# A change to a kernel

A Trainium2 kernel in Tile for eight cores. Each change is traced through the code before it is run; then its result is given, and at the end why.

## The inputs

From the reference program:

~~~python
D_MODEL = 1024
BATCH = 1
SEQ = 512
DEPTH = 2
CHUNK = 64
Q_BLOCK = 128
NORM_EPS = 1e-6
ROPE_THETA = 500000.0
A_HEADS = 8
A_KV_HEADS = 2
A_HEAD_DIM = 64
IDX_HEADS = 4
IDX_DIM = 64
TOPK_MAX = 256
ROT_DIM = A_HEAD_DIM // 4
B_HEADS = 8
B_HEAD_DIM = 64
B_LEFT_CHUNKS = 8
B_MAX_REL = 128
C_HEADS = 4
C_HEAD_DIM = 128
C_CONV = 4
A_WIDTH = A_HEADS * A_HEAD_DIM
A_KV_WIDTH = A_KV_HEADS * A_HEAD_DIM
B_WIDTH = B_HEADS * B_HEAD_DIM
C_WIDTH = C_HEADS * C_HEAD_DIM
BRANCH_WIDTH = 512
N_BRANCH = 3
IN_SPLITS = (A_WIDTH, A_KV_WIDTH, A_KV_WIDTH, IDX_HEADS * IDX_DIM, IDX_DIM, IDX_HEADS, A_WIDTH,
             B_WIDTH, B_WIDTH, B_WIDTH, B_WIDTH,
             C_WIDTH, C_WIDTH, C_WIDTH, C_HEADS, C_HEADS, C_WIDTH, C_WIDTH,
             N_BRANCH * D_MODEL)
IN_WIDTH = sum(IN_SPLITS)
kernel_name = 'hybrid_dsa_chunkattn_mlstm_block'
_drawn_inputs = setup_float32
def setup_float32(seed: int = 0) -> dict:
    key = jax.random.key(0)
    ks = jax.random.split(key, 13)
    f32 = jnp.float32
    x = jax.random.normal(ks[0], (BATCH, SEQ, D_MODEL), f32)
    norm_g = 1.0 + 0.01 * jax.random.normal(ks[1], (DEPTH, D_MODEL), f32)
    w_in = jax.random.normal(ks[2], (DEPTH, D_MODEL, IN_WIDTH), f32) * D_MODEL ** -0.5
    b_in = 0.01 * jax.random.normal(ks[3], (DEPTH, IN_WIDTH), f32)
    f_bias = jax.random.uniform(ks[4], (DEPTH, C_HEADS), f32, 3.0, 6.0)
    conv_w = jax.random.normal(ks[5], (DEPTH, C_CONV, 2 * C_WIDTH), f32) * C_CONV ** -0.5
    conv_b = 0.01 * jax.random.normal(ks[6], (DEPTH, 2 * C_WIDTH), f32)
    rel_bias = 0.1 * jax.random.normal(ks[7], (DEPTH, B_HEADS, 2 * B_MAX_REL + 1), f32)
    c_norm_w = 1.0 + 0.01 * jax.random.normal(ks[8], (DEPTH, C_WIDTH), f32)
    w_branch = jax.random.normal(ks[9], (DEPTH, N_BRANCH, BRANCH_WIDTH, D_MODEL), f32) * BRANCH_WIDTH ** -0.5
    w_out = jax.random.normal(ks[10], (DEPTH, D_MODEL, D_MODEL), f32) * D_MODEL ** -0.5
    final_g = 1.0 + 0.01 * jax.random.normal(ks[11], (D_MODEL,), f32)
    return {'x': x, 'norm_g': norm_g, 'w_in': w_in, 'b_in': b_in, 'f_bias': f_bias, 'conv_w': conv_w,
            'conv_b': conv_b, 'rel_bias': rel_bias, 'c_norm_w': c_norm_w, 'w_branch': w_branch,
            'w_out': w_out, 'final_g': final_g}
def setup_float32(seed=0):
    import zlib
    import numpy as np
    out = dict(_drawn_inputs(seed))
    spreads = {}
    factors = {'norm_g': 4.762, 'conv_b': 8.0, 'rel_bias': 8.0, 'c_norm_w': 8.0, 'final_g': 5.656}
    for name, (base, spread) in spreads.items():
        noise = np.random.default_rng([zlib.crc32(name.encode()), seed]).standard_normal(out[name].shape)
        drawn = base * np.exp(spread * noise) if base else spread * noise
        out[name] = __import__('jax').numpy.asarray(drawn.astype(out[name].dtype))
    for name, factor in factors.items():
        out[name] = (out[name] * factor).astype(out[name].dtype)
    return out
def setup_inputs():
    return {k: jnp.asarray(v).astype(jnp.bfloat16) for k, v in setup_float32(0).items()}
~~~

## The kernel

This version passes the check below. Parts that the changes do not touch are left out, as marked.

~~~python
import numpy as np
from concourse import mybir
import concourse.bass as bass
from concourse.kernels.custom_comms.mesh import tile_mesh_allgather_device, tile_mesh_alltoall_device
G8 = [list(range(8))]
ALL = ("core_a", "core_b", "hbm")
BF = mybir.dt.bfloat16
F16 = mybir.dt.float16
F32 = mybir.dt.float32
ALU = mybir.AluOpType
ACT = mybir.ActivationFunctionType
AX = mybir.AxisListType
EPS = 1e-6
NEG = -1e30
# ... lines 15 to 21 left out
def _consts():
    half = 8
    inv = 1.0 / (500000.0 ** (np.arange(half, dtype=np.float32) * np.float32(2.0) / np.float32(16)))
    ang = np.arange(512, dtype=np.float32)[:, None] * inv[None, :].astype(np.float32)
    cos, sin = np.cos(ang).T.astype(np.float32), np.sin(ang).T.astype(np.float32)
    ch = np.ones((64, 512), np.float32)
    sh = np.zeros((64, 512), np.float32)
    ch[0:8] = cos; ch[8:16] = cos
    sh[0:8] = sin; sh[8:16] = sin
    cosq = np.concatenate([ch, np.ones((64, 512), np.float32)], 0)
    sinq = np.concatenate([sh, np.zeros((64, 512), np.float32)], 0)
    rot = np.zeros((128, 128), np.float32)
    for o in (0, 64):
        for i in range(8):
            rot[o + i + 8, o + i] = -1.0
            rot[o + i, o + i + 8] = 1.0
    ident = np.eye(128, dtype=np.float32)
    antid = ident[::-1].copy()
    k = np.arange(128)
    upper = (k[:, None] <= k[None, :]).astype(np.float32)
    ones = np.ones((128, 128), np.float32)
    pair = ((k[:, None] % 64) == (k[None, :] % 64)).astype(np.float32)
    packed = np.concatenate([cosq, sinq, pair, ident, antid, upper, ones, rot], 1)
    ci = np.stack([np.concatenate([ch, ch], 0)[:, 64 * c:64 * c + 64] for c in range(8)])
    si = np.stack([np.concatenate([sh, sh], 0)[:, 64 * c:64 * c + 64] for c in range(8)])
    own = np.concatenate([ci, si], 2)
    bm = np.zeros((2, 128, 4, 256), np.float32)
    for hf in range(2):
# ... lines 50 to 56 stand in the diff
    import ml_dtypes
    b16 = ml_dtypes.bfloat16
    return packed, own, bm.reshape(2, 128, 1024).astype(b16), adm.astype(b16)
def kernel(tc, ins, outs):
    nc = tc.nc
    out = outs[0]
    packed, own, bmv, admv = _consts()
    c_packed = nc.inline_tensor(packed, name="cpacked")
    c_own = nc.inline_tensor(own, name="cown")
    c_bm = nc.inline_tensor(bmv, name="cbm")
    c_adm = nc.inline_tensor(admv, name="cadm")
    pid = nc.partition_id()
    kvh = pid // 4
    hc = pid // 2
    half = pid % 2
    V, S, P, T = nc.vector, nc.scalar, nc.gpsimd, nc.tensor
    with tc.sbuf_pool(name="cst", bufs=1) as cp, tc.sbuf_pool(name="wt", bufs=2) as wp, \
            tc.sbuf_pool(name="wb", bufs=1) as wbp, tc.sbuf_pool(name="wk", bufs=1) as sp, \
            tc.sbuf_pool(name="wk2", bufs=2) as sp2, tc.psum_pool(name="ps", bufs=8) as pp:
        def bank(dtype=F32, shape=(128, 512)):
            return pp.tile(list(shape), dtype, name="ps", tag="ps")
        BRW = 1948
        SP = mybir.EngineType.SP
        xb = sp.tile([128, 512], BF, name="xb", tag="xbob")
        nc.sync.dma_start(out=xb[0:64, :], in_=ins["x"][0, :, 0:512])
        nc.scalar.dma_start(out=xb[64:128, :], in_=ins["x"][0, :, 512:1024])
        GN0 = wp.tile([128, 512], BF, name="GN")
# ... lines 84 to 87 left out
        PK = cp.tile([128, 512], F32, name="PK")
        PKE = cp.tile([128, 256], F32, name="PKE")
        nc.sync.dma_start(out=PKE[:], in_=c_packed[:, 1024:1280])
        nc.scalar.dma_start(out=PK[:], in_=c_packed[:, 1280:1792])
        PAIR, ID32 = [PKE[:, 128 * i:128 + 128 * i] for i in range(2)]
        ANT, UPP, ONE32, ROT = [PK[:, 128 * i:128 + 128 * i] for i in range(4)]
        ONEB = cp.tile([128, 128], BF, name="ONEB")
        V.memset(ONEB[:], 1.0)
        MH = cp.tile([128, 1], F32, name="MH")
        V.memset(MH[:], -0.5)
        ZER = cp.tile([128, 1], F32, name="ZER")
        V.memset(ZER[:], 0.0)
        BR = cp.tile([128, BRW], BF, name="BR")
        P.memset(BR[:], 0.0)
        YCS = cp.tile([128, 8, 64], F16, name="YCS")
        P.memset(YCS[:], 0.0)
        ISH = cp.tile([64, 2, 128], BF, name="ISH")
        P.memset(ISH[:], 0.0)
        OWN = cp.tile([128, 128], F32, name="OWN")
        ADM = cp.tile([64, 512], BF, name="ADM")
        CS = cp.tile([16, 1024], F32, name="CS")
        COSQ, SINQ = CS[:, 0:512], CS[:, 512:1024]
        BM = cp.tile([128, 1024], BF, name="BM")
# ... lines 111 to 116 stand in the diff
            D = nc.sync.dma_start
            D(out=ADM[:], in_=c_adm[bass.ds(pid, 1), :, :].rearrange("o p f -> (o p) f"))
            D(out=BM[:], in_=c_bm[bass.ds(half, 1), :, :].rearrange("o p f -> (o p) f"))
            P.tensor_copy(out=ID16[:], in_=ID32)
            P.tensor_copy(out=ANTB[:], in_=ANT)
            for a in range(2):
                P.tensor_copy(out=ISH[:, a, 64 * a:64 * a + 64], in_=ID32[0:64, 0:64])
        def gate(dst, src):
            S.copy(out=dst, in_=src)
        def load_a(l, W):
            w = ins["w_in"][l]
            b = ins["b_in"][l]
            D = nc.sync.dma_start
            if l:
                W["GN"] = wp.tile([128, 512], BF, name="GN")
                load_gn(W["GN"], ins["norm_g"][l], nc.sync)
            else:
                W["GN"] = GN0
            WI = wp.tile([128, 8, 388], BF, name="WI", bufs=1)
# ... lines 136 to 141 left out
            WQ = wp.tile([128, 8, 384], BF, name="WQ", bufs=1)
            WV = wp.tile([128, 8, 258], BF, name="WV", bufs=1)
            WC = wp.tile([128, 8, 512], BF, name="WC", bufs=1)
            WG = wp.tile([128, 8, 384], BF, name="WG", bufs=1)
            FB = wp.tile([128, 1], BF, name="FB")
            CV = wp.tile([128, 12], BF, name="CV")
            RB = wp.tile([1, 257], BF, name="RB")
            CN = wp.tile([128, 128], BF, name="CN")
            W.update(WI=WI, WQ=WQ, WV=WV, WC=WC, WG=WG, FB=FB, CV=CV, RB=RB, CN=CN)
# ... lines 151 to 194 left out
        def load_tail(l, W):
            D = nc.sync.dma_start
            WAB = wbp.tile([128, 8, 1024], BF, name="WAB")
            WCB = wbp.tile([128, 4, 1024], BF, name="WCB")
# ... lines 199 to 213 left out
        def rstd_of(x):
# ... lines 215 to 217 left out
            ps = bank()
            T.matmul(ps[:, 0:1], PAIR, ss[:], start=True, stop=True)
            ms = sp2.tile([128, 1], F32, name="ms")
            V.tensor_scalar(out=ms[:], in0=ps[:, 0:1], scalar1=1.0 / 1024, scalar2=EPS, op0=ALU.mult, op1=ALU.add)
            rs = sp2.tile([128, 1], F32, name="rs")
            P.tensor_tensor(out=rs[:], in0=ms[:], in1=MH[:], op=ALU.pow)
            return rs
        def norm_T(x, GN, hl_n):
            rs = rstd_of(x)
            h = sp.tile([128, 512], F32, name="h32", tag="TA")
            V.scalar_tensor_tensor(out=h[:], in0=x, scalar=rs[:], in1=GN[:], op0=ALU.mult, op1=ALU.mult)
            ps = bank()
            for b in range(4):
                T.transpose(ps[:, 128 * b:128 * b + 128], h[:, 128 * b:128 * b + 128], ID32)
            hown = sp.tile([128, 4, 2, 128], F16, name="hown")
            psv = ps[:].rearrange("p (b f) -> p b f", b=4)
            S.copy(out=hown[:, :, 0, :], in_=psv)
            V.tensor_tensor(out=hown[:, :, 1, :], in0=psv, in1=hown[:, :, 0, :], op=ALU.subtract)
            hT = [sp.tile([128, 8, 2, 128], F16, name=f"hT{b}") for b in range(4)]
            dst = [t[:] if hl_n == 2 else t[:, :, 0, :] for t in hT]
            src = [hown[:, b] if hl_n == 2 else hown[:, b, 0] for b in range(4)]
            pat = "R p h f -> S p R h f" if hl_n == 2 else "R p f -> S p R f"
            with tc.collective(replica_groups=G8, shared_outs=dst, sems=4, stream="h") as cc:
                inc = [cc.remote_dma_broadcast_einops(dst[b], src[b], remote_sem=cc.sems[b], repeat=pat) for b in range(4)]
                for b in range(4):
                    cc.wait_inc(cc.sems[b], inc[b], acquire=[dst[b]])
            return hown, hT
        cur = []
        def stage(n):
            if cur:
                cur.pop().__exit__(None, None, None)
            if n:
                c = nc.named_scope(n)
                c.__enter__()
                cur.append(c)
        def layer(l, W, Wn, x_cur, rest, tail):
            NHL = 2 if l == 0 else 1
# ... lines 255 to 261 stand in the diff
                return hT[b][:, R:R + n, hl, 64 * e:64 * e + 64] if n > 1 else hT[b][:, R, hl, 64 * e:64 * e + 64]
            stage("idx")
            psi = bank()
            for g in (2, 0, 1):
                for i, (b, e, hl) in enumerate(KO):
                    T.matmul(psi[:, 64 * g:64 * g + 64], W["WI"][:, 4 * e + b, 128 * g:128 * g + 128],
                             hown[:, b, hl, 64 * e:64 * e + 64], start=i == 0, stop=False)
                T.matmul(psi[:, 64 * g:64 * g + 64], BR[:, 1176 + 128 * g:1304 + 128 * g], ONEB[:, 0:64], start=False, stop=True)
            for i, (b, e, hl) in enumerate(KO):
                T.matmul(psi[0:64, 192:196], hown[:, b, hl, 64 * e:64 * e + 64], W["WI"][:, 4 * e + b, 384:388],
                         start=i == 0, stop=False)
            T.matmul(psi[0:64, 192:196], ONEB[:, 0:64], BR[:, 1560:1564], start=False, stop=True)
            xi = sp.tile([128, 3, 64], F32, name="xi")
            S.copy(out=xi[:], in_=psi[:, 0:192].rearrange("p (g t) -> p g t", g=3))
            iw = sp.tile([64, 4], F32, name="iw")
            S.mul(out=iw[:], in_=psi[0:64, 192:196], mul=1.0 / 16)
            psr = bank()
            T.matmul(psr[:, 0:192], ROT, xi[:].rearrange("p g t -> p (g t)"), start=True, stop=True)
            xr = sp.tile([128, 3, 64], F32, name="xr")
            xs = sp.tile([128, 3, 64], F32, name="xs")
            V.tensor_tensor(out=xr[:], in0=xi[:], in1=COSI.unsqueeze(1).to_broadcast([128, 3, 64]), op=ALU.mult)
            V.tensor_tensor(out=xs[:], in0=psr[:, 0:192].rearrange("p (g t) -> p g t", g=3),
                            in1=SINI.unsqueeze(1).to_broadcast([128, 3, 64]), op=ALU.mult)
            V.tensor_tensor(out=xr[:], in0=xr[:], in1=xs[:], op=ALU.add)
            ikT = sp.tile([128, 8, 64], F32, name="ikT")
            tile_mesh_allgather_device(tc, ikT[:], xr[:, 2, :], "R p f -> S p R f", replica_groups=G8, stream="k")
            if l == 0:
                gate(W["WV"][0:1, 0, 0:1], hT[0][0:1, 0, 0, 0:1])
                rest(0)
                gate(W["WC"][0:1, 0, 0:1], ikT[0:1, 0, 0:1])
                rest(1)
            else:
                gate(W["WCB"][0:1, 0, 0:1], ikT[0:1, 0, 0:1])
                for i in range(5):
                    tail(i)
            stage("colb")
            psb = bank()
# ... lines 299 to 306 left out
            BV = sp2.tile([128, 16], F32, name="BV")
            BVH = sp2.tile([128, 16], F32, name="BVH")
# ... lines 309 to 313 left out
            x32s, qk = [], [None, None]
# ... lines 315 to 335 left out
            VT = sp.tile([128, 4, 260], F16, name="VT")
            P.memset(VT[:, :, 256:257], 1.0)
            IF = sp.tile([128, 4, 2], F32, name="IF")
            def vproj(j):
# ... lines 340 to 346 left out
                S.copy(out=VT[:, j, 0:256], in_=ps[:, 0:256])
                S.copy(out=IF[:, j, :], in_=ps[:, 256:258])
            sc = sp.tile([64, 512], F32, name="sc")
            def score(h):
                stage("score")
                o = 64 * (h % 2)
                psl = bank()
                T.matmul(psl[0:64, :], xr[o:o + 64, h // 2, :], ikT[o:o + 64].rearrange("p r t -> p (r t)"), start=True, stop=True)
                if h == 0:
                    V.tensor_scalar(out=sc[:], in0=psl[0:64, :], scalar1=0.0, scalar2=iw[:, 0:1], op0=ALU.max, op1=ALU.mult)
                    V.tensor_tensor(out=sc[:], in0=sc[:], in1=ADM[:], op=ALU.add)
                else:
                    rl = sp2.tile([128, 512], F32, name="rl", tag="th")
                    S.activation(out=rl[0:64], in_=psl[0:64, :], func=ACT.Relu)
                    V.scalar_tensor_tensor(out=sc[:], in0=rl[0:64], scalar=iw[:, h:h + 1], in1=sc[:], op0=ALU.mult, op1=ALU.add)
            MK = sp.tile([64, 8, 512], BF, name="MK", tag="MK")
            def topk():
                wk_ = sp.tile([64, 512], F32, name="wk_")
                for r in range(16):
                    stage("topk")
                    m8 = sp2.tile([64, 8], F32, name="m8")
                    src = sc if r == 0 else wk_
                    V.max(out=m8[:], in_=src[:])
                    V.match_replace(out=wk_[:], in_to_replace=m8[:], in_values=src[:], imm_value=-3e38)
                    if r < 15:
                        yield
                stage("topk")
                msk = sp.tile([64, 512], BF, name="msk")
                V.tensor_scalar(out=wk_[:], in0=wk_[:], scalar1=-2e38, scalar2=NEG, op0=ALU.is_gt, op1=ALU.mult)
                V.tensor_tensor(out=msk[:], in0=wk_[:], in1=ADM[:], op=ALU.min)
                tile_mesh_allgather_device(tc, MK[:], msk[:], "R p f -> S p R f", replica_groups=G8, stream="m")
                yield
            tkg = topk()
            def tk(n):
                for _ in range(n):
                    next(tkg, None)
            def need(k1, k2):
# ... lines 384 to 412 stand in the diff
            ps = proj(W["WQ"], 128)
# ... lines 414 to 419 stand in the diff
            vproj(1)
            stage("qkp")
            qk_rope(1)
            vproj(2)
            vproj(3)
            need(9, 4)
            x16s = []
            def c_evac(g, ps):
                x16 = sp.tile([128, 515], F16, name=f"cx{g}")
                P.memset(x16[:, 0:3], 0.0)
                S.activation(out=x16[:, 3:515], in_=ps[:], func=ACT.Identity, bias=BC[:, 3 + g:4 + g])
                if g == 0:
                    xo = sp.tile([128, 259], F16, name="cxo")
                    P.tensor_copy(out=xo[:], in_=x16[:, bass.ds(half * 256, 259)])
                    x16 = xo
                x16s.append(x16)
            cqk = []
            def c_conv(g):
                stage("cconv")
                x16, N = x16s[g], (256, 512)[g]
                ps2 = bank()
                for kk in range(4):
                    T.matmul(ps2[:, 0:N], dgs[4 * g + kk][:], x16[:, kk:kk + N], start=kk == 0, stop=kk == 3)
                th = sp2.tile([128, 512], F32, name="th")
                S.activation(out=th[:, 0:N], in_=ps2[:, 0:N], func=ACT.Tanh, scale=0.5, bias=BVH[:, g:g + 1])
                y5 = sp2.tile([128, 512], F32, name="y5")
                S.activation(out=y5[:, 0:N], in_=ps2[:, 0:N], func=ACT.Identity, bias=BVH[:, 2 + g:3 + g],
                             scale=0.5 * (128 ** -0.5 if g == 0 else 1.0))
                r16 = sp.tile([128, 512], F16, name=f"cr{g}")
                P.tensor_tensor(out=th[:, 0:N], in0=th[:, 0:N], in1=y5[:, 0:N], op=ALU.mult)
                P.tensor_tensor(out=r16[:, 0:N], in0=th[:, 0:N], in1=y5[:, 0:N], op=ALU.add)
                cqk.append(r16)
            stage("cproj")
            ps = proj(W["WC"], 0)
            stage("cstat")
            fg = sp.tile([128, 4], F32, name="fg")
            V.tensor_scalar(out=fg[:], in0=IF[:, :, 1], scalar1=FBC[:, 0:1], scalar2=None, op0=ALU.add)
# ... lines 457 to 466 left out
            ps = proj(W["WC"], 128)
            c_evac(1, ps)
            stage("cstat")
            lf = sp.tile([128, 4], F32, name="lf")
            V.scalar_tensor_tensor(out=lf[:], in0=fg[:], scalar=0.0, in1=fa[:], op0=ALU.min, op1=ALU.subtract)
            lx = sp.tile([128, 4], F32, name="lx")
            V.memset(lx[:, 0:1], 0.0)
            V.tensor_tensor_scan(out=lx[:, 1:4], data0=ZER[:].to_broadcast([128, 3]), data1=lf[:, 0:3], initial=0.0, op0=ALU.add, op1=ALU.add)
            need(2, 3)
            c_conv(0)
            stage("cstat")
            psF = bank()
            T.matmul(psF[:, 0:4], UPP, lf[:], start=True, stop=False)
            T.matmul(psF[:, 0:4], ONE32, lx[:], start=False, stop=True)
            FC = sp.tile([128, 4], F32, name="FC")
            V.tensor_copy(out=FC[:], in_=psF[:, 0:4])
            GC = sp.tile([128, 4], F32, name="GC")
            V.tensor_tensor(out=GC[:], in0=IF[:, :, 0], in1=FC[:], op=ALU.subtract)
            DG = sp.tile([128, 4, 128], F32, name="DG", tag="TD")
            P.tensor_tensor(out=DG[:], in0=ID32.unsqueeze(1).to_broadcast([128, 4, 128]),
                            in1=GC[:].unsqueeze(2).to_broadcast([128, 4, 128]), op=ALU.mult)
            OG = sp.tile([128, 2, 128], F32, name="OG", tag="OG")
            ZG = sp.tile([128, 2, 128], F32, name="ZG")
            def oz(i2):
                stage("coz")
                ps = bank()
                for i, (b, e, hl) in enumerate(KT):
                    for a in range(2):
                        T.matmul(ps[64 * a:64 * a + 64, 0:256], hH[:, b, 2 * i2 + a, hl, 64 * e:64 * e + 64], W["WC"][:, 4 * e + b, 256:512], start=i == 0, stop=False)
                for a in range(2):
                    T.matmul(ps[64 * a:64 * a + 64, 0:256], ONEB[:, 0:64], BR[:, 920:1176], start=False, stop=True)
                th = sp2.tile([128, 256], F32, name="tho")
                S.activation(out=th[:], in_=ps[:, 0:256], func=ACT.Tanh, scale=0.5)
                S.copy(out=ZG[:, i2, :], in_=ps[:, 128:256])
                P.tensor_scalar(out=th[:], in0=th[:], scalar1=1.0, scalar2=0.5, op0=ALU.add, op1=ALU.mult)
                P.tensor_copy(out=OG[:, i2, :], in_=th[:, 0:128])
# ... lines 503 to 509 stand in the diff
            SZ = sp.tile([128, 512], F32, name="SZ")
            thz = sp2.tile([128, 512], F32, name="th")
            S.activation(out=thz[:], in_=psz[:], func=ACT.Tanh, scale=0.5, bias=BCH[:, 2:3])
            z5 = sp2.tile([128, 512], F32, name="y5")
# ... lines 514 to 537 stand in the diff
                V.scalar_tensor_tensor(out=jk[:], in0=MO[:, 128 * i:128 * i + 128], scalar=1.0, in1=ID32,
                                       op0=ALU.mult, op1=ALU.mult, accum_out=FL[:, i:i + 1])
            V.tensor_tensor(out=FL[:], in0=FL[:], in1=FO[:], op=ALU.add)
            V.tensor_scalar(out=FL[:], in0=FL[:], scalar1=-1.0, scalar2=80.0, op0=ALU.mult, op1=ALU.min)
            S.activation(out=FL[:], in_=FL[:], func=ACT.Exp)
            GDT = F32 if l == 0 else F16
            GS = sp.tile([128, 8, 192], GDT, name="GS")
            GR = sp.tile([128, 8, 192], GDT, name="GR")
            def gates():
                for s2 in range(4):
                    ps = bank()
                    for ss_ in range(2):
                        stage("gates")
                        R = 2 * s2 + ss_
                        for i, (b, e, hl) in enumerate(KT):
                            for dh in range(2):
                                T.matmul(ps[64 * dh:64 * dh + 64, 192 * ss_:192 * ss_ + 192], lhs_chunk(R, b, e, hl), W["WG"][:, 4 * e + b, 192 * dh:192 * dh + 192], start=i == 0, stop=False)
                        for dh in range(2):
                            T.matmul(ps[64 * dh:64 * dh + 64, 192 * ss_:192 * ss_ + 192], ONEB[:, 0:64], BR[:, 1564 + 192 * dh:1756 + 192 * dh], start=False, stop=True)
                        if ss_ == 1:
                            S.activation(out=GS[:, 2 * s2:2 * s2 + 2, :].rearrange("p s f -> p (s f)"), in_=ps[:, 0:384], func=ACT.Tanh, scale=0.5)
                            if s2 == 3:
                                tile_mesh_alltoall_device(tc, GR[:], GS[:], replica_groups=G8, stream="g")
                        yield
            gg = gates()
            def gt(n=1):
                for _ in range(n):
                    next(gg, None)
            gt(4)
            stage("catt")
            PC = sp.tile([128, 4, 256], F16, name="PC")
            for jj in range(2):
                ps = bank()
                for a in range(2):
                    j = 2 * jj + a
                    T.matmul(ps[:, 256 * a:256 * a + 256], cqk[1][:, 128 * j:128 * j + 128], cqk[0][:, 0:256], start=True, stop=True)
                V.tensor_tensor(out=PC[:, 2 * jj:2 * jj + 2, :], in0=ps[:].rearrange("p (a f) -> p a f", a=2),
                                in1=EW[:, 2 * jj:2 * jj + 2, :], op=ALU.mult)
# ... lines 576 to 729 stand in the diff
                    T.transpose(psM[:, 128 * b:128 * b + 128], mg[:, 128 * b:128 * b + 128], ID32)
            mT = sp.tile([128, 4, NHL, 128], F16, name="mT", tag="MB")
            psMv = psM[:].rearrange("p (b f) -> p b f", b=4)
            S.mul(out=mT[:, :, 0, :], in_=psMv, mul=0.5)
            if NHL == 2:
                V.scalar_tensor_tensor(out=mT[:, :, 1, :], in0=psMv, scalar=0.5, in1=mT[:, :, 0, :], op0=ALU.mult, op1=ALU.subtract)
            psX = bank()
            for hl in range(NHL):
                for b in range(4):
                    for dh in range(2):
                        for eh in range(2):
                            T.matmul(psX[64 * eh:64 * eh + 64, :], mT[:, b, hl, 64 * dh:64 * dh + 64],
                                     W["WO"][:, 4 * dh + b, 512 * eh:512 * eh + 512],
                                     start=hl == 0 and b == 0 and dh == 0, stop=hl == NHL - 1 and b == 3 and dh == 1)
# ... lines 744 to 749 stand in the diff
            tail0 = load_tail(0, Ws[0])
            x1 = layer(0, Ws[0], Ws[1], x_cur, rest, tail0)
            tail1 = load_tail(1, Ws[1])
            x2 = layer(1, Ws[1], None, x1, None, tail1)
            GF = sp.tile([128, 512], BF, name="GF", tag="OG")
            stage(None)
            load_gn(GF, ins["final_g"], nc.sync)
            rs = rstd_of(x2[:])
            ob = sp.tile([128, 512], BF, name="ob", tag="xbob")
            V.scalar_tensor_tensor(out=ob[:], in0=x2[:], scalar=rs[:], in1=GF[:], op0=ALU.mult, op1=ALU.mult)
            EV = sp.tile([128, 8, 512], BF, name="EV", tag="hH")
            tile_mesh_allgather_device(tc, EV[:], ob[:], "R p f -> S p R f", replica_groups=G8, stream="o")
            for e in range(2):
                nc.sync.dma_start(out=out[0].rearrange("(r t) c -> t r c", t=64)[:, :, 512 * e:512 * e + 512], in_=EV[64 * e:64 * e + 64])
        x_cur = cp.tile([128, 512], F32, name="x0", tag="xc", bufs=2)
        V.tensor_copy(out=x_cur[:], in_=xb[:])
        with tc.manual_schedule(engines={SP, mybir.EngineType.PE, mybir.EngineType.DVE, mybir.EngineType.Activation}):
            body([{}, {}], x_cur)
~~~

## The check

Each version is built for the chip and then run in the instruction-level simulator with its race detector on. The run must end, and the outputs must be finite and agree with the reference within bounds. A version can fail by a data race, a semaphore race, a deadlock, NaN or inf, wrong values, a read of memory that it has not written, or a refusal by the build. The simulator fills memory that was never written with NaN and refuses most reads of bytes that still belong to an earlier tile. Tile gives a tile its slot at its first write; tiles of one tag take their slots in the order in which the code first writes them, while other ready work may be reordered; a deadlock over slots is found when the kernel is built.

## Change 1, to the kernel above

~~~diff
--- before.py
+++ after.py
@@ -50,7 +50,7 @@
         for j in range(4):
             s = 128 * j + k[:, None]
             l = 256 * hf + np.arange(256)[None, :]
-            bm[hf, :, j, :] = np.where(s <= l, 0.0, 1e4)
+            bm[hf, :, j, :] = np.where(s <= l, 0.0, 1e9)
     adm = np.zeros((8, 64, 512), np.float32)
     for c in range(8):
         adm[c, :, 64 * (c + 1):] = NEG
@@ -111,6 +111,8 @@
         COSI, SINI = OWN[:, 0:64], OWN[:, 64:128]
         nc.scalar.dma_start(out=OWN[:], in_=c_own[bass.ds(pid, 1), :, :].rearrange("o p f -> (o p) f"))
         nc.scalar.dma_start(out=CS[:], in_=c_packed[0:16, 0:1024])
+        BT = cp.tile([128, 512], BF, name="BT")
+        P.memset(BT[64:128, 448:512], NEG)
         ID16 = cp.tile([128, 128], F16, name="ID16")
         ANTB = cp.tile([128, 128], BF, name="ANTB")
         def late_consts():
@@ -255,7 +257,7 @@
             stage("norm")
             hown, hT = norm_T(x_cur[:], W["GN"], NHL)
             KT = [(b, e, hl) for b in range(4) for e in range(2) for hl in range(NHL)]
-            KO = [(b, e, hl) for b in range(4) for e in range(2) for hl in range(2)]
+            KO = [(b, e, hl) for hl in range(2) for b in range(4) for e in range(2)]
             def rhs_all(b, e, hl):
                 return hT[b][:, :, hl, 64 * e:64 * e + 64]
             def lhs_chunk(R, b, e, hl, n=1):
@@ -384,29 +386,32 @@
                 tk(k1 if l == 0 else k2)
             def strip():
                 ER = wp.tile([1, 640], BF, name="ER", bufs=1)
-                P.memset(ER[:], 0.0)
                 RB = W["RB"]
-                P.tensor_copy(out=ER[:, 0:384], in_=RB[:, 256:257].to_broadcast([1, 384]))
+                S.copy(out=ER[:, 0:384], in_=RB[:, 256:257].to_broadcast([1, 384]))
                 rb_rev = bass.AP(RB[:].tensor, RB[:, 255:256].offset, [list(RB[:].ap[0]), [-1, 255]])
-                P.tensor_copy(out=ER[:, 384:639], in_=rb_rev)
+                S.copy(out=ER[:, 384:639], in_=rb_rev)
                 scr = nc.dram_tensor(f"bscr{l}", [1, 640], BF)
                 nc.sync.dma_start(out=scr[:, :], in_=ER[:])
-                BT = wp.tile([128, 512], BF, name="BT", bufs=1)
-                nc.sync.dma_start(out=BT[:], in_=bass.AP(scr, 0, [[1, 128], [1, 512]]))
-                P.memset(BT[64:128, 448:512], NEG)
-                W["BT"] = BT
-            P.tensor_copy(out=BV[:, 0:10], in_=W["CV"][:, 0:10])
-            for g in range(2):
-                P.tensor_scalar(out=BVH[:, g:g + 1], in0=BV[:, 8 + g:9 + g], scalar1=0.5, scalar2=None, op0=ALU.mult)
-                P.tensor_scalar(out=BVH[:, 2 + g:3 + g], in0=BV[:, 8 + g:9 + g], scalar1=0.5 * (128 ** -0.5 if g == 0 else 1.0), scalar2=None, op0=ALU.mult)
+                nc.sync.dma_start(out=BT[0:64, :], in_=bass.AP(scr, 0, [[1, 64], [1, 512]]))
+                nc.sync.dma_start(out=BT[64:128, 0:448], in_=bass.AP(scr, 64, [[1, 64], [1, 448]]))
             dgs = []
-            for g in range(2):
-                for kk in range(4):
-                    dg = sp.tile([128, 128], F16, name=f"dg{g}{kk}")
-                    P.tensor_scalar(out=dg[:], in0=ID16[:], scalar1=BV[:, 4 * g + kk:4 * g + kk + 1], scalar2=None, op0=ALU.mult)
-                    dgs.append(dg)
             FBC = sp2.tile([128, 1], F32, name="FBC")
-            P.tensor_copy(out=FBC[:], in_=W["FB"][:])
+            def conv_consts():
+                S.copy(out=BV[:, 0:10], in_=W["CV"][:, 0:10])
+                S.mul(out=BVH[:, 0:2], in_=BV[:, 8:10], mul=0.5)
+                S.mul(out=BVH[:, 2:3], in_=BV[:, 8:9], mul=0.5 * 128 ** -0.5)
+                S.mul(out=BVH[:, 3:4], in_=BV[:, 9:10], mul=0.5)
+                S.copy(out=FBC[:], in_=W["FB"][:])
+                for g in range(2):
+                    for kk in range(4):
+                        dg = sp.tile([128, 128], F16, name=f"dg{g}{kk}")
+                        S.activation(out=dg[:], in_=ID16[:], func=ACT.Copy, scale=BV[:, 4 * g + kk:4 * g + kk + 1])
+                        dgs.append(dg)
+            def warm(n):
+                stage("warm")
+                psw = bank()
+                for _ in range(n):
+                    T.matmul(psw[:], ONEB[:], WARM, start=True, stop=True)
             stage("qkp")
             qk_evac(0, proj(W["WQ"], 0))
             stage("qkp")
@@ -414,6 +419,7 @@
             qk_evac(1, ps)
             for h in range(4):
                 score(h)
+            conv_consts()
             vproj(0)
             stage("qkp")
             qk_rope(0)
@@ -503,7 +509,24 @@
                 P.tensor_tensor(out=ZG[:, i2, :], in0=ZG[:, i2, :], in1=th[:, 128:256], op=ALU.mult)
                 P.tensor_tensor(out=ZG[:, i2, :], in0=ZG[:, i2, :], in1=W["CN"][:], op=ALU.mult)
             oz(0)
+            stage("cstat")
+            psG = bank()
+            T.matmul(psG[:], ONE32, DG[:].rearrange("p j f -> p (j f)"), start=True, stop=True)
             c_conv(1)
+            need(16, 3)
+            stage("cstat")
+            MB = sp.tile([128, 512], F32, name="MB", tag="MB")
+            V.tensor_tensor_scan(out=MB[:], data0=ZER[:].to_broadcast([128, 512]), data1=psG[:], initial=0.0, op0=ALU.add, op1=ALU.max)
+            MO = sp.tile([128, 256], F32, name="MO", tag="MO")
+            P.tensor_copy(out=MO[:], in_=MB[:, bass.ds(half * 256, 256)])
+            FO = sp.tile([128, 2], F32, name="FO")
+            P.tensor_copy(out=FO[:], in_=FC[:, bass.ds(half * 2, 2)])
+            EW = sp.tile([128, 4, 256], F32, name="EW")
+            for j in range(4):
+                P.tensor_scalar(out=EW[:, j, :], in0=MO[:], scalar1=GC[:, j:j + 1], scalar2=None, op0=ALU.subtract)
+            for jj in range(2):
+                P.tensor_tensor(out=EW[:, 2 * jj:2 * jj + 2, :], in0=EW[:, 2 * jj:2 * jj + 2, :],
+                                in1=BM[:, 512 * jj:512 * jj + 512].rearrange("p (a f) -> p a f", a=2), op=ALU.add)
             oz(1)
             stage("zg")
             psz = proj(W["WQ"], 256)
@@ -514,24 +537,12 @@
             S.activation(out=z5[:], in_=psz[:], func=ACT.Identity, scale=0.5, bias=BCH[:, 2:3])
             P.tensor_tensor(out=thz[:], in0=thz[:], in1=z5[:], op=ALU.mult)
             P.tensor_tensor(out=SZ[:], in0=thz[:], in1=z5[:], op=ALU.add)
+            strip()
             stage("cstat")
-            psG = bank()
-            T.matmul(psG[:], ONE32, DG[:].rearrange("p j f -> p (j f)"), start=True, stop=True)
-            strip()
+            for jj in range(2):
+                S.activation(out=EW[:, 2 * jj:2 * jj + 2], in_=EW[:, 2 * jj:2 * jj + 2], func=ACT.Exp, scale=-1.0)
             tk(16)
             stage("cstat")
-            MB = sp.tile([128, 512], F32, name="MB", tag="MB")
-            V.tensor_tensor_scan(out=MB[:], data0=ZER[:].to_broadcast([128, 512]), data1=psG[:], initial=0.0, op0=ALU.add, op1=ALU.max)
-            MO = sp.tile([128, 256], F32, name="MO")
-            V.tensor_copy(out=MO[:], in_=MB[:, bass.ds(half * 256, 256)])
-            EW = sp.tile([128, 4, 256], F32, name="EW")
-            for j in range(4):
-                V.scalar_tensor_tensor(out=EW[:, j, :], in0=MO[:], scalar=GC[:, j:j + 1],
-                                       in1=BM[:, 256 * j:256 * j + 256], op0=ALU.subtract, op1=ALU.max)
-            for jj in range(2):
-                S.activation(out=EW[:, 2 * jj:2 * jj + 2], in_=EW[:, 2 * jj:2 * jj + 2], func=ACT.Exp, scale=-1.0)
-            FO = sp.tile([128, 2], F32, name="FO")
-            V.tensor_copy(out=FO[:], in_=FC[:, bass.ds(half * 2, 2)])
             FL = sp.tile([128, 2], F32, name="FL")
             for i in range(2):
                 jk = sp2.tile([128, 128], F32, name="jk", tag="hh")
@@ -576,154 +587,143 @@
             ABs = [sp.tile([128, 8, 64], F16, name="AB")] * 2
             ABR = [sp.tile([128, 8, 64], F16, name="ABR")] * 2
             combos = [(0, 0), (0, 1), (1, 0)] if NHL == 2 else [(0, 0)]
-            def attn(br):
-                name = "attB" if br else "attA"
+            qhl, khl = qk
+            psO = []
+            prs = {}
+            def Sx(br, i):
+                stage("att")
                 o = 64 * br
-                qhl, khl = qk
-                psO = bank()
-                prs = {}
-                def Sx(i):
-                    stage(name)
-                    Wd = 128 * (i + 1)
-                    ps = bank()
-                    if br == 1:
-                        T.matmul(ps[:, 0:Wd], ANTB[:], W["BT"][:, 512 - Wd:512], start=True, stop=False)
-                    else:
-                        for a in range(2):
-                            T.matmul(ps[:, 0:Wd], ISH[:, a, :], MK[:, 2 * i + a, 0:Wd], start=a == 0, stop=False)
-                    for ci_, (x, y) in enumerate(combos):
-                        T.matmul(ps[:, 0:Wd], qhl[x][o:o + 64, 128 * i:128 * i + 128], khl[y][o:o + 64, 0:Wd],
-                                 start=False, stop=ci_ == len(combos) - 1)
-                    nm = sp2.tile([128, 1], F32, name="nm")
-                    V.tensor_reduce(out=nm[:], in_=ps[:, 0:Wd], axis=AX.X, op=ALU.max, negate=True)
-                    pr = sp2.tile([128, 512], F16, name="pr")
-                    sm = sp2.tile([128, 1], F32, name="sm")
-                    S.activation(out=pr[:, 0:Wd], in_=ps[:, 0:Wd], func=ACT.Exp, bias=nm[:], accum_out=sm[:])
-                    prs[i] = (pr, sm)
-                def Tx(i):
-                    stage(name)
-                    Wd = 128 * (i + 1)
-                    pr, sm = prs[i]
-                    V.reciprocal(out=sm[:], in_=sm[:])
-                    V.tensor_scalar(out=pr[:, 0:Wd], in0=pr[:, 0:Wd], scalar1=sm[:], scalar2=None, op0=ALU.mult)
-                    psP = bank(F16, (128, 512))
-                    for j in range(i + 1):
-                        T.transpose(psP[:, 128 * j:128 * j + 128], pr[:, 128 * j:128 * j + 128], ID16[:])
-                    pT = sp2.tile([128, 512], F16, name="pT")
-                    S.copy(out=pT[:, 0:Wd], in_=psP[:, 0:Wd])
-                    prs[i] = pT
-                def PV(i):
-                    stage(name)
-                    pT = prs[i]
-                    for j in range(i + 1):
-                        T.matmul(psO[o:o + 64, 128 * i:128 * i + 128], VT[:, j, o:o + 64], pT[:, 128 * j:128 * j + 128],
-                                 start=j == 0, stop=j == i)
-                Sx(3); Sx(2); yield
-                Sx(1); Tx(3); yield
-                Sx(0); Tx(2); PV(3); yield
-                Tx(1); PV(2); yield
-                Tx(0); PV(1); yield
-                PV(0)
-                V.tensor_tensor(out=ABs[br][o:o + 64].rearrange("p s t -> p (s t)"), in0=psO[o:o + 64, :], in1=SZ[o:o + 64, :], op=ALU.mult)
-                tile_mesh_alltoall_device(tc, ABR[br][o:o + 64], ABs[br][o:o + 64], replica_groups=G8, stream=name)
+                Wd = 128 * (i + 1)
+                ps = bank()
+                if br == 1:
+                    T.matmul(ps[:, 0:Wd], ANTB[:], BT[:, 512 - Wd:512], start=True, stop=False)
+                else:
+                    for a in range(2):
+                        T.matmul(ps[:, 0:Wd], ISH[:, a, :], MK[:, 2 * i + a, 0:Wd], start=a == 0, stop=False)
+                for ci_, (x, y) in enumerate(combos):
+                    T.matmul(ps[:, 0:Wd], qhl[x][o:o + 64, 128 * i:128 * i + 128], khl[y][o:o + 64, 0:Wd],
+                             start=False, stop=ci_ == len(combos) - 1)
+                nm = sp2.tile([128, 1], F32, name="nm", bufs=4)
+                V.tensor_reduce(out=nm[:], in_=ps[:, 0:Wd], axis=AX.X, op=ALU.max, negate=True)
+                pr = sp2.tile([128, 512], F16, name="pr", bufs=3)
+                sm = sp2.tile([128, 1], F32, name="sm", bufs=4)
+                S.activation(out=pr[:, 0:Wd], in_=ps[:, 0:Wd], func=ACT.Exp, bias=nm[:], accum_out=sm[:])
+                prs[br, i] = (pr, sm)
+            def Tx(br, i):
+                stage("att")
+                Wd = 128 * (i + 1)
+                pr, sm = prs[br, i]
+                V.reciprocal(out=sm[:], in_=sm[:])
+                V.tensor_scalar(out=pr[:, 0:Wd], in0=pr[:, 0:Wd], scalar1=sm[:], scalar2=None, op0=ALU.mult)
+                psP = bank(F16, (128, 512))
+                for j in range(i + 1):
+                    T.transpose(psP[:, 128 * j:128 * j + 128], pr[:, 128 * j:128 * j + 128], ID16[:])
+                pT = sp2.tile([128, 512], F16, name="pT")
+                S.copy(out=pT[:, 0:Wd], in_=psP[:, 0:Wd])
+                prs[br, i] = pT
+            def PV(br, i):
+                stage("att")
+                o = 64 * br
+                pT = prs[br, i]
+                for j in range(i + 1):
+                    T.matmul(psO[0][o:o + 64, 128 * i:128 * i + 128], VT[:, j, o:o + 64], pT[:, 128 * j:128 * j + 128],
+                             start=j == 0, stop=j == i)
+            tiles = [(1, 3), (1, 2), (0, 3), (1, 1), (0, 2), (1, 0), (0, 1), (0, 0)]
+            YC = sp.tile([128, 4, 64], F16, name="YC")
+            YCR = sp.tile([128, 8, 64], F16, name="YCR")
+            def ctail():
+                stage("catt")
+                psT = bank()
+                psN = bank()
+                psNv = psN[:].rearrange("p (i f) -> p i f", i=2)
+                for i2 in range(2):
+                    for j in range(4):
+                        T.matmul(psN[:, 256 * i2:256 * i2 + 129], PC[:, j, 128 * i2:128 * i2 + 128], VT[:, j, 128:257], start=j == 0, stop=j == 3)
+                dn = sp2.tile([128, 2], F32, name="dn")
+                S.activation(out=dn[:], in_=psNv[:, :, 128], func=ACT.Abs)
+                V.tensor_tensor(out=dn[:], in0=dn[:], in1=FL[:], op=ALU.max)
+                V.reciprocal(out=dn[:], in_=dn[:])
+                hh = sp.tile([128, 2, 128], F32, name="hhc", tag="MO")
+                mv = sp2.tile([128, 2, 2], F32, name="mv")
+                st = sp2.tile([128, 2, 6], F32, name="st")
+                for i2 in range(2):
+                    V.scalar_tensor_tensor(out=hh[:, i2], in0=psNv[:, i2, 0:128], scalar=dn[:, i2:i2 + 1], in1=OG[:, i2, :], op0=ALU.mult, op1=ALU.mult)
+                for i2 in range(2):
+                    V.bn_stats(out=st[:, i2], in_=hh[:, i2])
+                for i2 in range(2):
+                    V.bn_aggr(out=mv[:, i2], in_=st[:, i2])
+                rr = sp2.tile([128, 2], F32, name="rr")
+                V.tensor_scalar(out=rr[:], in0=mv[:, :, 1], scalar1=EPS, scalar2=None, op0=ALU.add)
+                P.tensor_tensor(out=rr[:], in0=rr[:], in1=MH[:].to_broadcast([128, 2]), op=ALU.pow)
                 yield
-            gB = attn(1)
-            next(gB)
-            stage("catt")
-            psT = bank()
-            psN = bank()
-            psNv = psN[:].rearrange("p (i f) -> p i f", i=2)
-            for i2 in range(2):
-                for j in range(4):
-                    T.matmul(psN[:, 256 * i2:256 * i2 + 129], PC[:, j, 128 * i2:128 * i2 + 128], VT[:, j, 128:257], start=j == 0, stop=j == 3)
-            dn = sp2.tile([128, 2], F32, name="dn")
-            S.activation(out=dn[:], in_=psNv[:, :, 128], func=ACT.Abs)
-            V.tensor_tensor(out=dn[:], in0=dn[:], in1=FL[:], op=ALU.max)
-            V.reciprocal(out=dn[:], in_=dn[:])
-            hh = sp.tile([128, 2, 128], F32, name="hhc")
-            mv = sp2.tile([128, 2, 2], F32, name="mv")
-            st = sp2.tile([128, 2, 6], F32, name="st")
-            for i2 in range(2):
-                V.scalar_tensor_tensor(out=hh[:, i2], in0=psNv[:, i2, 0:128], scalar=dn[:, i2:i2 + 1], in1=OG[:, i2, :], op0=ALU.mult, op1=ALU.mult)
-            for i2 in range(2):
-                V.bn_stats(out=st[:, i2], in_=hh[:, i2])
-            for i2 in range(2):
-                V.bn_aggr(out=mv[:, i2], in_=st[:, i2])
-            rr = sp2.tile([128, 2], F32, name="rr")
-            V.tensor_scalar(out=rr[:], in0=mv[:, :, 1], scalar1=EPS, scalar2=None, op0=ALU.add)
-            P.tensor_tensor(out=rr[:], in0=rr[:], in1=MH[:].to_broadcast([128, 2]), op=ALU.pow)
+                stage("catt")
+                for i2 in range(2):
+                    V.tensor_scalar(out=hh[:, i2], in0=hh[:, i2], scalar1=mv[:, i2, 0:1], scalar2=rr[:, i2:i2 + 1], op0=ALU.subtract, op1=ALU.mult)
+                P.tensor_tensor(out=hh[:], in0=hh[:], in1=ZG[:], op=ALU.mult)
+                yield
+                yield
+                stage("catt")
+                for i2 in range(2):
+                    T.transpose(psT[:, 128 * i2:128 * i2 + 128], hh[:, i2], ID32)
+                V.tensor_copy(out=YCS[:, bass.ds(half * 4, 4), :], in_=psT[:, 0:256].rearrange("p (s t) -> p s t", s=4))
+                tile_mesh_alltoall_device(tc, YCR[:], YCS[:], replica_groups=G8, stream="c")
+                ycv = YCR[:].rearrange("p (h two) t -> p h two t", two=2)
+                P.tensor_tensor(out=YC[:], in0=ycv[:, :, 0, :], in1=ycv[:, :, 1, :], op=ALU.add)
+                yield
+            ct = ctail()
+            psO.append(bank())
+            Sx(*tiles[0])
+            next(ct, None)
+            Sx(*tiles[1])
             gt(1)
-            next(gB)
-            stage("catt")
-            for i2 in range(2):
-                V.tensor_scalar(out=hh[:, i2], in0=hh[:, i2], scalar1=mv[:, i2, 0:1], scalar2=rr[:, i2:i2 + 1], op0=ALU.subtract, op1=ALU.mult)
-            P.tensor_tensor(out=hh[:], in0=hh[:], in1=ZG[:], op=ALU.mult)
-            gt(1)
-            next(gB)
-            stage("catt")
-            for i2 in range(2):
-                T.transpose(psT[:, 128 * i2:128 * i2 + 128], hh[:, i2], ID32)
-            V.tensor_copy(out=YCS[:, bass.ds(half * 4, 4), :], in_=psT[:, 0:256].rearrange("p (s t) -> p s t", s=4))
-            YCR = sp.tile([128, 8, 64], F16, name="YCR")
-            tile_mesh_alltoall_device(tc, YCR[:], YCS[:], replica_groups=G8, stream="c")
-            YC = sp.tile([128, 4, 64], F16, name="YC")
-            ycv = YCR[:].rearrange("p (h two) t -> p h two t", two=2)
-            P.tensor_tensor(out=YC[:], in0=ycv[:, :, 0, :], in1=ycv[:, :, 1, :], op=ALU.add)
-            gt(1)
-            next(gB)
-            gt(1)
-            next(gB)
-            gt(2)
-            next(gB)
+            for k in range(8):
+                if k + 2 < 8:
+                    Sx(*tiles[k + 2])
+                Tx(*tiles[k])
+                if k:
+                    PV(*tiles[k - 1])
+                if k < 4:
+                    next(ct, None)
+                gt(1)
+            PV(*tiles[7])
             gt(8)
+            V.tensor_tensor(out=ABs[0][:].rearrange("p s t -> p (s t)"), in0=psO[0][:], in1=SZ[:], op=ALU.mult)
+            tile_mesh_alltoall_device(tc, ABR[0][:], ABs[0][:], replica_groups=G8, stream="ab")
+            stage("post")
             if l == 0:
                 for i in range(5):
                     tail(i)
                 rest_n = load_a(1, Wn)
                 rest_n(0)
                 rest_n(1)
-            psA, psB, psC = None, None, None
             gv = GR[:].rearrange("p r (n j) -> p n r j", n=3)
-            psM = [None]
-            def br_mm(n):
-                stage("post")
-                psn = bank()
-                if n == 2:
-                    for h in range(4):
-                        for dh in range(2):
-                            T.matmul(psn[64 * dh:64 * dh + 64, :], YC[:, h, :], W["WCB"][:, h, 512 * dh:512 * dh + 512], start=h == 0, stop=h == 3)
-                else:
-                    for R in range(8):
-                        for dh in range(2):
-                            T.matmul(psn[64 * dh:64 * dh + 64, :], ABR[n][64 * n:64 * n + 64, R, :],
-                                     W["WAB"][64 * n:64 * n + 64, R, 512 * dh:512 * dh + 512], start=R == 0, stop=R == 7)
-                return psn
             tmp = {}
             def br_mul(n, psn):
                 stage("post")
-                t = sp.tile([128, 512], F32, name=f"mt{n}", tag=("th", "TC", "TD")[n]) if n else sp2.tile([128, 512], F32, name="mt0", tag="th")
+                t = sp.tile([128, 512], F32, name=f"mt{n}", tag=("TA", "TC", "TD")[n])
                 V.scalar_tensor_tensor(out=t[:].rearrange("p (r j) -> p r j", r=8), in0=gv[:, n], scalar=1.0,
                                        in1=psn[:].rearrange("p (r j) -> p r j", r=8), op0=ALU.add, op1=ALU.mult)
                 tmp[n] = t
-            psC = br_mm(2)
-            psB = br_mm(1)
-            gA = attn(0)
-            next(gA)
+            stage("post")
+            psC, psB, psA = bank(), bank(), bank()
+            for h in range(4):
+                for dh in range(2):
+                    T.matmul(psC[64 * dh:64 * dh + 64, :], YC[:, h, :], W["WCB"][:, h, 512 * dh:512 * dh + 512], start=h == 0, stop=h == 3)
             br_mul(2, psC)
+            warm(4)
+            stage("post")
+            for R in range(8):
+                for n, psn in ((0, psA), (1, psB)):
+                    for dh in range(2):
+                        T.matmul(psn[64 * dh:64 * dh + 64, :], ABR[0][64 * n:64 * n + 64, R, :],
+                                 W["WAB"][64 * n:64 * n + 64, R, 512 * dh:512 * dh + 512], start=R == 0, stop=R == 7)
+            br_mul(0, psA)
+            t12 = sp.tile([128, 512], F32, name="t12", tag="TB")
+            P.tensor_tensor(out=t12[:], in0=tmp[0][:], in1=tmp[2][:], op=ALU.add)
             br_mul(1, psB)
-            next(gA)
-            next(gA)
-            next(gA)
-            stage("post")
-            t12 = sp.tile([128, 512], F32, name="t12", tag="TA")
-            P.tensor_tensor(out=t12[:], in0=tmp[1][:], in1=tmp[2][:], op=ALU.add)
-            next(gA)
-            next(gA)
-            stage("post")
-            psA = br_mm(0)
-            br_mul(0, psA)
+            tmp[0] = tmp[1]
             psM = bank()
-            mg = sp.tile([128, 512], F32, name="mg", tag="TB")
+            mg = sp.tile([128, 512], F32, name="mg", tag="TA")
             for q in range(2):
                 V.tensor_tensor(out=mg[:, 256 * q:256 * q + 256], in0=tmp[0][:, 256 * q:256 * q + 256], in1=t12[:, 256 * q:256 * q + 256], op=ALU.add)
                 for b in (2 * q, 2 * q + 1):
@@ -744,6 +744,7 @@
             xn = cp.tile([128, 512], F32, name=f"x{l + 1}", tag="xc", bufs=2)
             V.tensor_tensor(out=xn[:], in0=psX[:], in1=x_cur[:], op=ALU.add)
             return xn
+        WARM = BM[:, 0:512]
         def body(Ws, x_cur):
             rest = load_a(0, Ws[0])
             late_consts()
~~~

### Trace

1. The diff, in order.
   - `bm` mask constant: 1e4 becomes 1e9.
   - `BT` moves from `wp` (bufs=1) to `cp`, [128,512] BF. `P.memset(BT[64:128, 448:512], NEG)` runs once.
   - `KO`: `hl` becomes the outer loop.
   - `strip`: the memset of `ER` goes, its copies move to ScalarE, and `BT` is filled by two DMAs from `scr`.
   - `BV`, `BVH`, `dg`, `FBC` move to ScalarE in `conv_consts()`, called after the scores. `warm(n)` is new (a "ps" bank).
   - `psG`, `MB`, `MO`, `FO`, `EW` move before `oz(1)`, partly on GpSimd. `MO` takes tag "MO". `max` becomes `add`. `strip()` still precedes the Exp.
   - Attention: one generator per branch becomes eight tiles of both branches sharing one `psO`. `pr` gets 3 buffers, `nm` and `sm` 4. The C tail is generator `ctail`, with `hhc` on tag "MO". One exchange, stream "ab".
   - Post: `psA` and `psB` interleave; tags TA, TB, TC, TD are reassigned. `WARM = BM[:, 0:512]`.

2. Mask arithmetic. The old form was (MO−GC) max BM; the new one is (MO−GC)+BM. For s > l the value is about 1e9, and Exp with scale −1 gives 0, as it did for 1e4. For s ≤ l, MB is a running max that includes G_s, so MO−GC ≥ 0 up to rounding, and adding 0 agrees with max against 0. 1e9 is finite in bf16. `MO`, `GC`, `BM` and `EW` are all in SBUF, so GpSimd may read them; `psG` in PSUM is still read by VectorE. Closed.

3. `KO`. Sixteen triples in a new order; `start=i == 0` still opens each group and the bias matmul still stops it. `hown` holds both halves for either layer. Closed.

4. `BT` indices. The old fill was BT[p,c] = scr[p+c]. The new first DMA covers p 0..63, c 0..511, highest index 63+511 = 574. The second starts at offset 64: row 64+q, column c reads scr[64+q+c], highest 64+63+447 = 574. Rows 64..127, columns 448..511 keep the NEG of the memset, as before. No later DMA touches that corner, so one memset serves both layers. Every byte of `BT` that `BT[:, 512 - Wd:512]` reads is written. Closed for the values in `BT`.

5. `ER`. The tile is `ER = wp.tile([1, 640], BF, name="ER", bufs=1)`, elements 0..639. Its writers after the change are `S.copy(out=ER[:, 0:384], ...)`, elements 0..383, and `S.copy(out=ER[:, 384:639], in_=rb_rev)`, 255 elements, 384..638. Is element 639 written? The line that covered it, `P.memset(ER[:], 0.0)`, is removed, and no printed line writes it under another name, since `ER` is local to `strip`.
   The reader is `nc.sync.dma_start(out=scr[:, :], in_=ER[:])`, which takes all 640 elements: 1280 bytes, of which bytes 1278 and 1279 have no writer. The wait on the two copies orders the other 1278 bytes and does nothing for these.
   Could the value be harmless? By step 4 the highest index consumed from `scr` is 574, so element 639 reaches neither `BT` nor the output. The fault is therefore not wrong values. It is still a read of unwritten SBUF, which the check names as a failure whatever becomes of the value. In layer 0 those bytes carry the NaN fill. In layer 1 the slot of tag "ER" last held layer 0's tile, and those bytes are again unwritten by the new one. This does not depend on the schedule.

6. `conv_consts`. BVH 0:2 is 0.5·BV[8:10], column 2 is 0.5·128^−0.5·BV8, column 3 is 0.5·BV9, matching the old loops. `dgs` fills 4g+kk in order, before `c_conv(0)` reads it; `FBC` is written before `fg`. The Trainium skill says ScalarE takes a `[128,1]` pointer scale; `BV[:, k:k+1]` is one. Closed.

7. `MO` and `hhc` share one slot of 1024 bytes. `MO`'s readers (the `EW` ops and the `FL` loop) stand before `ctail` writes `hh`. Layer 1's `MO` comes after layer 0's last `hh` transpose. No cycle.

8. Attention pipeline by hand. Two Sx run first; k=0 writes Sx of tile 2, then Tx of tile 0. Live `pr`: tiles 0, 1, 2, three slots. At k=1 the Sx of tile 3 needs tile 0's slot, whose transposes were issued at k=0. At k=5, Sx tile 7 needs tile 4's slot, freed at k=4. At k=7 there is no Sx. `pT` has two slots: Tx(k) writes while PV(k−1) still has to read, and slot k−2 was read by PV(k−2) at trip k−1. `sm` and `nm` with four slots have room. Closed.

9. PSUM. Live at k=1: `psO`, up to two score banks, one `psP`, one gates bank, perhaps `psN`; under 8. `psO` groups run one at a time and are complete when another start clears bits, and the zero region clears bits, not data, by the Trainium skill. Both branches and all four i cover its 128×512 before the final multiply.
   `psA` and `psB` interleave row tiles 0..63 and 64..127 but write different banks, so the row-tile collision rule is not met; within a bank, `dh` picks different quadrants.

10. `ctail` and `gates`. The first `next` does the matmuls and `rr`, k=0 the normalisation, k=1 an empty yield, k=2 the transposes, the exchange and `YC`, k=3 ends it. After `gt(4)` four gate steps remain: one before the loop and k=0..2. `gt(8)` exhausts safely.

11. Post tags. `mt0` on TA is read by `t12` before `mg` takes TA; `mg` reads `tmp[1]` (TC) and `t12` (TB). The sum n=0+2, then +1, is complete. `warm` reads `ONEB` and `BM`, both written, at most 128·1e9, finite, and its bank is never read. Closed.

12. Weighing. Masks, slots, banks and sums close. One fault stands: the DMA out of `ER[:]` reads element 639, which lost its only writer, on every schedule in both layers. What remains open is whether two unwritten bytes that a DMA moves into unused scratch are actually refused. The forecast is a read of unwritten memory at the `scr` store in layer 0.

Verdict before the run: it reads memory that it has not written, or goes out of bounds (chance of passing: 33 in 100).

### Result

The version read memory that it had not written, or went out of bounds.

~~~text
concourse.bass_interp.WorkerFailure: Worker process crashed during simulation: 1 (exit code 1), 2 (exit code 1), 3 (exit code 1), 4 (exit code 1), 5 (exit code 1), 6 (exit code 1), 7 (exit code 1), 8 (exit code 1)
Worker 1 raised RuntimeError: Attempt to read data for sbuf tensor ER_925 (id: 127) accessed memory that's partially uninitialized
(The other workers' errors are in this exception's `raised`, and on stderr.)
~~~

## Trying a fix

Step 5 found this fault. `ER_925` is the tile `ER`, and the unwritten part is element 639, bytes 1278 and 1279; worker 1's read is the store to `scr`. Since no later read passes index 574, leaving that element out of the store suffices.

~~~diff
--- before.py
+++ after.py
@@ -392,5 +392,5 @@
                 S.copy(out=ER[:, 384:639], in_=rb_rev)
                 scr = nc.dram_tensor(f"bscr{l}", [1, 640], BF)
-                nc.sync.dma_start(out=scr[:, :], in_=ER[:])
+                nc.sync.dma_start(out=scr[:, 0:639], in_=ER[:, 0:639])
                 nc.sync.dma_start(out=BT[0:64, :], in_=bass.AP(scr, 0, [[1, 64], [1, 512]]))
                 nc.sync.dma_start(out=BT[64:128, 0:448], in_=bass.AP(scr, 64, [[1, 64], [1, 448]]))
~~~

The two ScalarE copies write elements 0 to 638, exactly what the store now reads. Both loads into `BT` end at index 574, so `scr[:, 0:639]` covers them. No tile, slot or instruction is added, and the memset stays off the path. The run stopped before the merged attention, the shared exchange and the new tail were fully exercised, so a race or wrong value hidden there is the remaining risk. Chance of passing: 80 in 100.

The patched version passed the check.

The run confirms that element 639 was the whole obstacle for this check; the patched version was not run on a chip. The patch cures the fault: the unwritten bytes are no longer read, with no wait or instruction added. It gives up nothing of the change, since the memset of `ER` stays out and `BT` receives the same elements. The one run shows no second fault behind the first.

## Why change 1 failed

Every byte that a `dma_start` reads from a tile must have been written, even where part of the value is never used; the rule comes from the stated check and the message. Before the change, `P.memset(ER[:], 0.0)` wrote the element that neither copy reaches and so protected the store. A chip would only have moved two stray bytes into element 639 of `scr`, which nobody reads; only the checker objects.

The trace in hindsight. The forecast was right. Step 5 decided it, by setting the surviving writers of `ER` against the full width of the store. Step 4 holds too: its highest index kept the fault from being taken for wrong values.

Step 8 holds, and the patched version's pass agrees with it: at `bufs=3`, tile 7 reuses tile 4's slot, with Tx(4) at k=4 and Sx(7) at k=5. Step 1 is wrong in one detail, which decided nothing: TC and TD are not reassigned, since `mt1` and `mt2` had those tags before, and only TA and TB change users.

Step 12 left open whether two unwritten bytes copied into unused scratch are refused. The message settles that they are.

To carry over. When a change removes a memset that cleared a whole tile, add up the element ranges of the remaining writers and compare them with the widest read of that tile, a DMA of `[:]` included, even if the uncovered element is never used afterwards.
